# A change to a kernel

A Trainium2 kernel in Tile for eight cores. Each change is traced through the code before it is run; then its result is given, and at the end why.

## The inputs

From the reference program:

~~~python
D_MODEL = 1024
BATCH = 1
SEQ = 4096
DEPTH = 1
CHUNK = 64
EPS = 1e-6
DN_HEADS = 4
DN_HEAD_DIM = 128
DN_WIDTH = DN_HEADS * DN_HEAD_DIM
CONV_K = 4
SW_HEADS = 8
SW_KV_HEADS = 2
SW_GROUP = SW_HEADS // SW_KV_HEADS
SW_HEAD_DIM = 64
SW_WIDTH = SW_HEADS * SW_HEAD_DIM
SW_KV_WIDTH = SW_KV_HEADS * SW_HEAD_DIM
WINDOW = 128
WINDOW_CHUNKS = WINDOW // CHUNK
ROPE_THETA = 10000.0
D_MIX = DN_WIDTH + SW_WIDTH
IN_SPLITS = (DN_WIDTH, DN_WIDTH, DN_WIDTH, DN_WIDTH, DN_HEADS, DN_HEADS,
             SW_WIDTH, SW_KV_WIDTH, SW_KV_WIDTH, SW_WIDTH)
IN_COLS = int(sum(IN_SPLITS))
IN_OFFSETS = [int(o) for o in np.cumsum(IN_SPLITS)[:-1]]
kernel_name = "hybrid_gated_deltanet_swa_sink_sandwich"
_drawn_inputs = setup_float32
def setup_float32(seed: int = 0) -> dict:
    key = jax.random.key(0)
    ks = jax.random.split(key, 12)
    x = jax.random.normal(ks[0], (BATCH, SEQ, D_MODEL), jnp.float32)
    pre_norm_w = 1.0 + 0.05 * jax.random.normal(ks[1], (DEPTH, D_MODEL), jnp.float32)
    w_in = jax.random.normal(ks[2], (DEPTH, D_MODEL, IN_COLS), jnp.float32) * D_MODEL ** -0.5
    conv_w = jax.random.normal(ks[3], (DEPTH, CONV_K, 3 * DN_WIDTH), jnp.float32) * CONV_K ** -0.5
    a_init = jax.random.uniform(ks[4], (DEPTH, DN_HEADS), jnp.float32, 1.0, 16.0)
    dn_a_log = jnp.log(a_init)
    dt = jnp.exp(jax.random.uniform(ks[5], (DEPTH, DN_HEADS), jnp.float32,
                                    np.log(1e-3), np.log(1e-1)))
    dn_dt_bias = dt + jnp.log(-jnp.expm1(-dt))
    dn_out_norm_w = 1.0 + 0.05 * jax.random.normal(ks[6], (DEPTH, DN_HEAD_DIM), jnp.float32)
    sw_sinks = 0.5 * jax.random.normal(ks[7], (DEPTH, SW_HEADS), jnp.float32)
    w_out = jax.random.normal(ks[8], (DEPTH, D_MIX, D_MODEL), jnp.float32) * D_MIX ** -0.5
    post_norm_w = 1.0 + 0.05 * jax.random.normal(ks[9], (DEPTH, D_MODEL), jnp.float32)
    return {"x": x, "pre_norm_w": pre_norm_w, "w_in": w_in, "conv_w": conv_w,
            "dn_a_log": dn_a_log, "dn_dt_bias": dn_dt_bias, "dn_out_norm_w": dn_out_norm_w,
            "sw_sinks": sw_sinks, "w_out": w_out, "post_norm_w": post_norm_w}
def setup_float32(seed=0):
    import zlib
    import numpy as np
    out = dict(_drawn_inputs(seed))
    spreads = {}
    factors = {'sw_sinks': 64.0}
    for name, (base, spread) in spreads.items():
        noise = np.random.default_rng([zlib.crc32(name.encode()), seed]).standard_normal(out[name].shape)
        drawn = base * np.exp(spread * noise) if base else spread * noise
        out[name] = __import__('jax').numpy.asarray(drawn.astype(out[name].dtype))
    for name, factor in factors.items():
        out[name] = (out[name] * factor).astype(out[name].dtype)
    return out
def setup_inputs():
    return {k: jnp.asarray(v).astype(jnp.bfloat16) for k, v in setup_float32(0).items()}
~~~

## The kernel

This version passes the check below. Lines that stand in the diff are not repeated here, as marked.

~~~python
from contextlib import ExitStack
import numpy as np
from concourse import bass, mybir
from concourse.replica_groups import get_cc_xor_peer_info
BF = mybir.dt.bfloat16
F32 = mybir.dt.float32
A = mybir.AluOpType
AF = mybir.ActivationFunctionType
AX = mybir.AxisListType
T = 256
NW = 2
HALO = 64
W0 = 3
D = 1024
NEG = -1.0e30
LEVELS = ((1, 2), (2, 8), (8, 32), (32, 128))
C_Q, C_K, C_V, C_ZA, C_BA, C_QB, C_KB, C_VB, C_ZB = 0, 512, 1024, 1536, 2048, 2056, 2568, 2696, 2824
ALL = [list(range(8))]
def input_shard_spec():
    return {}
def _const_f32():
    i = np.arange(128)
    tri = (i[:, None] <= i[None, :]).astype(np.float32)
    ones = np.ones((128, 128), np.float32)
    return np.concatenate([tri, ones], 1)
def _const_misc():
    i = np.arange(128)
    j, k = i[:, None], i[None, :]
    cols = [np.eye(128), np.where(j > k, NEG, 0.0)]
    for b, big in LEVELS:
        cols.append(((j // big == k // big) & (j // b < k // b)).astype(np.float32))
    rot = np.zeros((64, 64))
    for a in range(32):
        rot[a, a + 32] = -1.0
        rot[a + 32, a] = 1.0
    for g in range(2):
        dup = np.zeros((128, 128))
        dup[g * 64 + (i % 64), i] = 1.0
        r = np.zeros((128, 128))
        r[g * 64:(g + 1) * 64, :] = np.concatenate([rot.T, rot.T], 1)
        cols += [dup, r]
    rf = np.zeros((128, 128))
    rf[:64, :64] = rot.T
    rf[64:, 64:] = rot.T
    cols.append(rf)
    cols.append(np.ones((128, 128)))
    return np.concatenate(cols, 1).astype(np.float32)
def _const_trig():
    pos = np.arange(-HALO, 4096, dtype=np.float64)
    p = np.arange(128) % 32
    ang = (10000.0 ** (-p * 2.0 / 64.0))[:, None] * pos[None, :]
    return np.stack([np.cos(ang), np.sin(ang)], 1).astype(np.float32)
def kernel(tc, ins, outs):
    nc = tc.nc
    with ExitStack() as es:
        _body(tc, nc, es, ins, outs)
# ... lines 57 to 69 stand in the diff
    sets = {0: "natural_log_exp_and_others", 1: "silu_and_others"}
    def _after(late, early):
        tc.add_manual_dep(late.ins, early.ins.name, mybir.DependencyInfo(mybir.DependencyClass.NoSync, mybir.DependencyReason.DATA), reason="act table")
    def act(out_, in_, func, grp=0, **kw):
        G = groups
        if grp != G["id"]:
            G["id"] = grp
            G["prev"], G["cur"] = G["cur"], []
            G["load"] = ACT.preload_act_table_set(sets[grp % 2])
            for p_ in G["prev"]:
                _after(G["load"], p_)
        r_ = ACT.activation(out_, in_, func, **kw)
        _after(r_, G["load"])
        G["cur"].append(r_)
        return r_
    cur = {"g": 0}
    def lx(out_, in_, func, **kw):
# ... lines 87 to 95 stand in the diff
            SP.dma_start(out=h[:], in_=x[0, bass.ds(pid * T + (t0 - HALO), HALO), :])
        return h, m
    xt = {0: load_x(0)}
    t_f = nc.inline_tensor(_const_f32(), name="c_f32")
    t_m = nc.inline_tensor(_const_misc(), name="c_misc")
    t_t = nc.inline_tensor(_const_trig(), name="c_trig")
    first = np.zeros((8, 128, 1), np.float32)
    first[1:] = 1.0
    t_h = nc.inline_tensor(first, name="c_first")
    fm = np.zeros((8, 1, 128), np.float32)
    fm[0, 0, :64] = NEG
    t_fm = nc.inline_tensor(fm, name="c_fm")
    W = cst.tile([128, 8, 3336], BF, name="W")
    wv = w_in[0].rearrange("(k p) c -> p k c", p=128)
    def load_w(c0, c1):
        SP.dma_start(out=W[:, :, c0:c1], in_=wv[:, :, c0:c1])
    load_w(C_K, C_K + 256)
    load_w(C_K + 256, C_V)
    cf = cst.tile([128, 256], F32, name="cf")
    SP.dma_start(out=cf[:], in_=t_f[:, :])
    tri, ones_f = cf[:, 0:128], cf[:, 128:256]
    nm = 12
    cm = cst.tile([128, nm, 128], BF, name="cm")
    POOL.dma_start(out=cm[:].rearrange("p a b -> p (a b)"), in_=t_m[:, :])
    ident, negm = cm[:, 0, :], cm[:, 1, :]
    lvm = [cm[:, 2 + i, :] for i in range(4)]
    dup = [(cm[:, 6 + 2 * g, :], cm[:, 7 + 2 * g, :]) for g in range(2)]
    rfull = cm[:, 10, :]
    ones_b = cm[:, 11, :]
    hm = cst.tile([64, 1], F32, name="hm")
    SP.dma_start(out=hm[:], in_=t_h[bass.ds(pid, 1), 0:64, :].rearrange("a p f -> p (a f)"))
    fmf = cst.tile([1, 128], F32, name="fmf")
    SP.dma_start(out=fmf[:], in_=t_fm[bass.ds(pid, 1), :, :].rearrange("a p f -> p (a f)"))
    fmb = cst.tile([1, 128], BF, name="fmb")
    DVE.tensor_copy(fmb[:], fmf[:])
    trig = []
    for w in range(NW):
        tb = wk.tile([128, 2, HALO + T], BF, name="trb", bufs=2)
        POOL.dma_start(out=tb[:], in_=t_t[:, :, bass.ds(pid * T + w * 8 * T, HALO + T)])
        trig.append(tb)
    vec = cst.tile([64, 128], BF, name="vec")
    DVE.memset(vec[:], 0)
    SP.dma_start(out=vec[0:8, :], in_=ins["pre_norm_w"][0, :].rearrange("(k p) -> k p", p=128))
    SP.dma_start(out=vec[8:56, :], in_=ins["conv_w"][0, :, :].rearrange("i (c p) -> (i c) p", p=128))
    SP.dma_start(out=vec[56:57, :], in_=ins["dn_out_norm_w"][:, :])
    pv = ptile([128, 64], BF)
    PE.transpose(pv[:], vec[:], ident[0:64, 0:64])
    vecT = cst.tile([128, 64], F32, name="vecT")
    DVE.tensor_copy(vecT[:], pv[:])
    wpre, cw, wn = vecT[:, 0:8], vecT[:, 8:56], vecT[:, 56:57]
    sk = cst.tile([128, 4], BF, name="sk")
    for hh in range(2):
        SP.dma_start(out=sk[hh * 64:(hh + 1) * 64, :], in_=ins["sw_sinks"][0:1, :].rearrange("a (p h) -> a p h", h=2)[0, :, hh].partition_broadcast(64))
    ab = cst.tile([128, 8], BF, name="ab")
    SP.dma_start(out=ab[:, 0:4], in_=ins["dn_a_log"][0, :].partition_broadcast(128))
    SP.dma_start(out=ab[:, 4:8], in_=ins["dn_dt_bias"][0, :].partition_broadcast(128))
    sink = cst.tile([128, 4], F32, name="sink")
    DVE.tensor_copy(sink[:], sk[:])
    dtb = cst.tile([128, 4], F32, name="dtb")
    DVE.tensor_copy(dtb[:], ab[:, 4:8])
    nea = cst.tile([128, 4], F32, name="nea")
    act(nea[:], ab[:, 0:4], AF.Exp, grp=0)
    DVE.tensor_scalar(out=nea[:], in0=nea[:], scalar1=-1.0, scalar2=None, op0=A.mult)
    epc = cst.tile([128, 4], F32, name="epc")
    DVE.memset(epc[:, 0:1], 1e-6)
    DVE.memset(epc[:, 1:2], 1.28e-10)
    DVE.memset(epc[:, 2:3], 1.0)
    eps6, epso, one = epc[:, 0:1], epc[:, 1:2], epc[:, 2:3]
    xt[1] = load_x(1)
    for c0, c1 in ((C_Q, C_K), (C_V, C_ZA), (C_BA, C_BA + 8), (C_ZA, C_BA), (C_ZB, 3336), (C_QB, C_ZB)):
        load_w(c0, c1)
    wpost = cst.tile([128, D], BF, name="wpost")
    SP.dma_start(out=wpost[:], in_=ins["post_norm_w"][0, :].partition_broadcast(128))
    ev = cst.tile([128, 9, 1024], BF, name="ev")
    DVE.memset(ev[:, 0, 0:512], 0)
    qbd = [cst.tile([128, NC, 2, 64], BF, name=f"qbd{i}") for i in range(2)]
    for t_ in qbd:
        DVE.memset(t_[:], 0)
    diag = cst.tile([128, 12, 4, 128], BF, name="diag")
    for ct in (4, 5, 6, 7, 0, 1, 2, 3, 8, 9, 10, 11):
        POOL.tensor_tensor(out=diag[:, ct], in0=ident.unsqueeze(1).to_broadcast([128, 4, 128]),
                           in1=cw.rearrange("p (i c) -> p c i", c=12)[:, ct, :].unsqueeze(2).to_broadcast([128, 4, 128]), op=A.mult)
    def rstd_of(ss, np_, scale):
        l = wk.tile([128, 1], F32, name="rl", bufs=4)
        lx(l[0:np_, :], ss, AF.Ln, scale=scale, bias=eps6[0:np_, :])
        r = wk.tile([128, 1], F32, name="rr", bufs=4)
        lx(r[0:np_, :], l[0:np_, :], AF.Exp, scale=-0.5)
        return r
    st = [dict() for _ in range(NW)]
    def front_x(w):
        S = st[w]
# ... lines 187 to 226 stand in the diff
        za = wk.tile([128, 4, T], BF, name="za", bufs=2)
        zb = wk.tile([128, 4, T], BF, name="zb", bufs=2)
        S["za"], S["zb"] = za, zb
        for c0, z in ((C_ZA, za), (C_ZB, zb)):
# ... lines 231 to 278 stand in the diff
                if firstc:
                    PE.matmul(ps[:, c, :], lhsT=ones_b[0:1, :], rhs=fmb[:], start=False, stop=True)
            mx = wk.tile([128, NC], F32, name="mx", bufs=2)
            DVE.tensor_reduce(out=mx[:], in_=ps[:], op=A.max, axis=AX.X)
            skc = sink[:, p4:p4 + 1].to_broadcast([128, NC])
# ... lines 284 to 324 stand in the diff
                PE.matmul(ps[:, h * NU + u:h * NU + u + 1], lhsT=ksq[:, h, u * 128:(u + 1) * 128], rhs=ones_b[:, 0:1], start=True, stop=True)
        z = wk.tile([128, 2, 4, NU], F32, name="z")
        pmv = pm[:, 0:8 * NU].rearrange("p (u a h) -> p a h u", u=NU, a=2)
        DVE.tensor_tensor(out=z[:, 0], in0=pmv[:, 1], in1=dtb[:].unsqueeze(2).to_broadcast([128, 4, NU]), op=A.add)
        DVE.tensor_scalar(out=z[:, 1], in0=pmv[:, 0], scalar1=-1.0, scalar2=None, op0=A.mult)
        e = wk.tile([128, 2, 4, NU], F32, name="e")
        DVE.scalar_tensor_tensor(out=e[:], in0=z[:], scalar=-1.0, in1=z[:], op0=A.mult, op1=A.max)
        lx(e[:], e[:], AF.Exp, scale=-1.0)
        lx(e[:], e[:], AF.Ln, bias=one)
        sp = wk.tile([128, 2, 4, NU], F32, name="sp")
        DVE.scalar_tensor_tensor(out=sp[:], in0=z[:], scalar=0.0, in1=e[:], op0=A.max, op1=A.add)
        g = wk.tile([128, 4, NU], F32, name="g")
        DVE.tensor_tensor(out=g[:], in0=sp[:, 0], in1=nea[:].unsqueeze(2).to_broadcast([128, 4, NU]), op=A.mult)
        ls = wk.tile([128, NT], F32, name="ls")
        lx(ls[:], ps[:, 0:NT], AF.Ln, bias=eps6)
        lc = wk.tile([128, NT], F32, name="lc")
# ... lines 341 to 346 stand in the diff
        PE.matmul(pg[:, 32:32 + NT], lhsT=ones_f, rhs=gf, start=True, stop=True)
        eG = wk.tile([128, NT], F32, name="eG")
        lx(eG[:], pg[:, 0:NT], AF.Exp)
        gl = wk.tile([128, NT], F32, name="gl")
        lx(gl[:], pg[:, 32:32 + NT], AF.Exp)
        bj = wk.tile([128, NT], F32, name="bj")
        DVE.tensor_tensor(out=bj[:], in0=pg[:, 0:NT], in1=lc[:], op=A.add)
        DVE.tensor_scalar(out=bj[:], in0=bj[:], scalar1=-1.0, scalar2=None, op0=A.mult)
        ct = wk.tile([128, NT], F32, name="ct")
        DVE.tensor_tensor(out=ct[:], in0=pg[:, 32:32 + NT], in1=bj[:], op=A.add)
# ... lines 357 to 362 stand in the diff
        KQ, VT = S["KQ"], S["VT"]
        pk = ptile([128, NT, 128], BF)
        pv_ = ptile([128, NT, 128], BF)
# ... lines 366 to 371 stand in the diff
        ke = wk.tile([128, NT, 128], BF, name="ke", bufs=1)
        kt = wk.tile([128, NT, 128], BF, name="kt")
        vp = wk.tile([128, NT, 128], BF, name="vp")
        def bc(t):
            return t[:].unsqueeze(2).to_broadcast([128, NT, 128])
        DVE.tensor_tensor(out=ke[:], in0=pk[:], in1=bc(S["eG"]), op=A.mult)
# ... lines 378 to 390 stand in the diff
        for q in range(NT // 4):
            pg = ptile([128, 4, 128])
            for j in range(4):
# ... lines 394 to 403 stand in the diff
                h, u = divmod(n2 * 2 + j, NU)
                us = slice(u * 128, (u + 1) * 128)
# ... lines 406 to 411 stand in the diff
        S = st[w]
        UK = S["UK"]
        V = [None] * (NT // 4)
        VTr = [None] * (NT // 4)
        Um = []
        def mkum(l):
            um = wk.tile([128, NT, 128], BF, name="um", bufs=2)
            eng = POOL if l else DVE
            eng.tensor_tensor(out=um[:], in0=UK[:], in1=lvm[l].unsqueeze(1).to_broadcast([128, NT, 128]), op=A.mult)
            Um.append(um)
        mkum(0)
        mkum(1)
        ib = ident.unsqueeze(1).to_broadcast([128, 4, 128])
        def mm4(lhs, rhs):
            p = ptile([128, 4, 128])
            for j in range(4):
# ... lines 428 to 434 stand in the diff
            DVE.tensor_tensor(out=v[:], in0=ib, in1=Um[0][:, s, :], op=A.subtract)
            p = mm4(lambda j: Um[0][:, q * 4 + j, :], lambda j: ident)
# ... lines 437 to 464 stand in the diff
            p = mm4(lambda j: S["ke"][:, q * 4 + j, :], lambda j: V[q][:, j, :])
# ... lines 466 to 471 stand in the diff
        V, kcn, vp, kt, UQ, qe, gl = (S[k] for k in ("V", "kcn", "vp", "kt", "UQ", "qe", "gl"))
        ol = wk.tile([128, 4, T], BF, name="ol", bufs=2)
        qf = wk.tile([128, 4, T], BF, name="qf", bufs=2)
        snd = wk.tile([128, 2, 4, 128], BF, name="snd")
# ... lines 476 to 481 stand in the diff
                us = slice(u * 128, (u + 1) * 128)
                sp = SP_[h]
                pw = ptile([128, 2, 128])
                if u == 0:
                    PE.matmul(pw[:, 0, :], lhsT=V[q][:, j, :], rhs=vp[:, n, :], start=True, stop=True)
                    PE.matmul(pw[:, 1, :], lhsT=kcn[q][:, j, :], rhs=ident, start=True, stop=True)
                else:
# ... lines 489 to 496 stand in the diff
                    if lhs is not None:
                        PE.matmul(pq[:, a, :], lhsT=lhs, rhs=qe[:, n, :], start=True, stop=False)
                    PE.matmul(pq[:, a, :], lhsT=wt[:, a, :], rhs=UQ[:, n, :], start=lhs is None, stop=True)
                ACT.copy(ol[:, h, us], pq[:, 0, :])
                ACT.copy(qf[:, h, us], pq[:, 1, :])
                pn = ptile([128, 2, 128])
                PE.matmul(pn[:], lhsT=kt[:, n, :], rhs=wt[:], start=True, stop=True)
                sn = wk.tile([128, 2, 128], BF, name="sn", bufs=5)
                if u == 0:
                    DVE.tensor_copy(sn[:, 0, :], pn[:, 0, :])
                    DVE.scalar_tensor_tensor(out=sn[:, 1, :], in0=ident, scalar=gl[:, n:n + 1], in1=pn[:, 1, :], op0=A.mult, op1=A.add)
# ... lines 508 to 513 stand in the diff
            POOL.tensor_copy(snd[:, 0, h, :], SP_[h][:, 0, :])
        ACT.copy(snd[:, 1], pt[:])
    def exchange(w):
        S = st[w]
        with tc.collective(replica_groups=ALL, shared_outs=[ev[:, 1:9, :]], sems=1) as cc:
# ... lines 519 to 546 stand in the diff
            DVE.tensor_tensor(out=o[:], in0=p[:], in1=ol[:, hs, :], op=A.add)
# ... lines 548 to 561 stand in the diff
            ts_ = slice(t * 128, (t + 1) * 128)
            xr = wk.tile([128, D], BF, name="xn", bufs=2)
            ACT.dma_start(out=xr[:], in_=x[0, bass.ds(pid * T + (w * 8 * T + t * 128), 128), :])
            yo = wk.tile([128, D], BF, name="yo", bufs=2)
# ... lines 566 to 577 stand in the diff
            for c in range(2):
                cs = slice(c * 512, (c + 1) * 512)
# ... lines 580 to 585 stand in the diff
        with tc.collective(replica_groups=ALL, shared_outs=[land], sems=1, stream="out", alternate_barrier_sems=True) as cc:
            (recv,) = cc.sems
            for arm in tc.SwitchCoreId([mybir.EngineType.Pool, mybir.EngineType.SP], n=512):
                r = arm.logical % 8
                if r:
                    pi = get_cc_xor_peer_info(arm.logical, r, node_id_4=arm.node_id_4)
                    cc.remote_dma(land[r], yo[:], remote_sem=recv, pid=pi.peer_pid, routing_id=pi.peer_routing_id, dma_engine_mask=pi.peer_dma_mask)
                else:
                    cc.wait_entry_barrier(synchronizes=[])
                    tot = sum(get_cc_xor_peer_info(arm.logical + q, q, node_id_4=arm.node_id_4).peer_dma_mask.bit_count() for q in range(1, 8))
                    cc.wait_inc(recv, tot, acquire=[land])
                    for q in range(8):
# ... lines 598 to 629 stand in the diff
~~~

## The check

Each version is built for the chip and then run in the instruction-level simulator with its race detector on. The run must end, and the outputs must be finite and agree with the reference within bounds. A version can fail by a data race, a semaphore race, a deadlock, NaN or inf, wrong values, a read of memory that it has not written, or a refusal by the build. The simulator fills memory that was never written with NaN and refuses most reads of bytes that still belong to an earlier tile. Tile gives a tile its slot at its first write; tiles of one tag take their slots in the order in which the code first writes them, while other ready work may be reordered; a deadlock over slots is found when the kernel is built. The race detector takes semaphore waits and drains, with what follows from them, as order. Queue order serves between TensorE's matmuls and transposes, except in the row-tile case below; on another engine it does not order a compute instruction's write after an earlier compute instruction's read, whatever the distance. It also counts as data races, when nothing orders them, two engines on one PSUM bank and 32-partition quadrant, reads included; two matmuls from different row tiles of one tiling mode into one bank and quadrant; and two Pool instructions in which different Q7 cores both read or both write the same 16 partitions, the cores being counted from each operand's start partition. A wait on an engine's compute instruction covers its earlier compute instructions. Most reads of SBUF or PSUM bytes last written under another tensor's name are refused, padding included.

## Change 1, to the kernel above

~~~diff
--- before.py
+++ after.py
@@ -57,13 +57,50 @@
 def _body(tc, nc, es, ins, outs):
     cst = es.enter_context(tc.sbuf_pool(name="cst", bufs=1))
     wk = es.enter_context(tc.sbuf_pool(name="wk", bufs=1))
-    pj = es.enter_context(tc.psum_pool(name="pj", bufs=3))
-    pp = es.enter_context(tc.psum_pool(name="pp", bufs=5))
+    pools = {n: es.enter_context(tc.psum_pool(name="ps" + n, bufs=b)) for n, b in (("A", 3), ("B", 3), ("C", 2))}
     x, w_in = ins["x"], ins["w_in"]
     out = outs[0]
-    PE, ACT, DVE, POOL, SP = nc.tensor, nc.scalar, nc.vector, nc.gpsimd, nc.sync
-    def ptile(shape, dt=F32, tag="ps"):
-        return (pj if tag == "pj" else pp).tile(shape, dt, name=tag, tag=tag)
+    ACT, DVE, POOL, SP = nc.scalar, nc.vector, nc.gpsimd, nc.sync
+    clk = [0.0]
+    class _Tensor:
+        def _cost(self, o, rows):
+            n = 1
+            for d in o.shape[1:]:
+                n *= d
+            clk[0] += max(30.0, n * 0.52) * (4 if rows.dtype == F32 else 1)
+        def matmul(self, out_, lhsT, rhs, **kw):
+            self._cost(out_, lhsT)
+            return nc.tensor.matmul(out_, lhsT=lhsT, rhs=rhs, **kw)
+        def transpose(self, out_, in_, identity):
+            self._cost(out_, in_)
+            return nc.tensor.transpose(out_, in_, identity)
+    PE = _Tensor()
+    def ptile(shape, dt=F32, tag="A"):
+        return pools[tag].tile(shape, dt, name="ps" + tag, tag="ps" + tag)
+    def run(*gens):
+        live = [[0.0, g_] for g_ in gens]
+        for e_ in live:
+            e_[0] = clk[0]
+        while live:
+            pick = next((e_ for e_ in live if e_[0] <= clk[0]), None)
+            if pick is None:
+                pick = min(live, key=lambda e_: e_[0])
+                clk[0] = pick[0]
+            try:
+                lat = next(pick[1])
+                pick[0] = clk[0] + lat
+            except StopIteration:
+                live.remove(pick)
+    def seq(*gens):
+        for g_ in gens:
+            yield from g_
+    flags = set()
+    def wait_flag(f):
+        while f not in flags:
+            yield 300.0
+    def set_flag(f):
+        flags.add(f)
+        yield 0.0
     pid = nc.partition_id()
     NC = T // 64
     groups = {"id": -1, "prev": [], "cur": [], "load": None}
@@ -87,9 +124,10 @@
         return act(out_, in_, func, grp=cur["g"], **kw)
     def load_x(w):
         t0 = w * 8 * T
-        h = wk.tile([64, D], BF, name="xh")
-        m = wk.tile([128, T // 128, D], BF, name="xm")
-        SP.dma_start(out=m[:], in_=x[0, bass.ds(pid * T + t0, T), :].rearrange("(t p) d -> p t d", p=128))
+        h = wk.tile([64, D], BF, name="xh", bufs=2)
+        m = [wk.tile([128, D], BF, name="yo" if w else "xn", bufs=2) for _ in range(T // 128)]
+        for t in range(T // 128):
+            SP.dma_start(out=m[t][:], in_=x[0, bass.ds(pid * T + (t0 + t * 128), 128), :])
         if w == 0:
             SP.dma_start(out=h[:], in_=x[0, bass.ds((pid * T + (4096 - HALO)) % 4096, HALO), :])
         else:
@@ -187,40 +225,61 @@
         hT = wk.tile([128, 8, HALO + T], BF, name="hT", bufs=2)
         S["hT"] = hT
         h, m = xt[w]
-        for src, np_, off in ((h[:], 64, 0),) + tuple((m[:, t, :], 128, HALO + t * 128) for t in range(T // 128)):
-            xn = wk.tile([128, D], BF, name="xn", bufs=2)
+        for src, np_, off in tuple((m[t][:], 128, HALO + t * 128) for t in range(T // 128)) + ((h[:], 64, 0),):
+            junk = wk.tile([128, D], BF, name="snd")
             ss = wk.tile([128, 1], F32, name="ss", bufs=4)
-            ACT.activation(xn[0:np_, :], src, AF.Square, accum_out=ss[0:np_, :])
+            ACT.activation(junk[0:np_, :], src, AF.Square, accum_out=ss[0:np_, :])
             r = rstd_of(ss[0:np_, :], np_, 1.0 / D)
             if off == 0 and w == 0:
                 DVE.tensor_scalar(out=r[0:64, :], in0=r[0:64, :], scalar1=hm[:], scalar2=None, op0=A.mult)
-            DVE.tensor_scalar(out=xn[0:np_, :], in0=src, scalar1=r[0:np_, :], scalar2=None, op0=A.mult)
+            DVE.tensor_scalar(out=src, in0=src, scalar1=r[0:np_, :], scalar2=None, op0=A.mult)
             p = ptile([128, 8, 128], BF)
             for k in range(8):
-                PE.transpose(p[:, k, 0:np_], xn[0:np_, k * 128:(k + 1) * 128], ident[0:np_, 0:np_])
+                PE.transpose(p[:, k, 0:np_], src[:, k * 128:(k + 1) * 128], ident[0:np_, 0:np_])
             DVE.tensor_tensor(out=hT[:, :, off:off + np_], in0=p[:, :, 0:np_], in1=wpre.unsqueeze(2).to_broadcast([128, 8, np_]), op=A.mult)
-    def proj(hT, c0, lo, n, tag="pj"):
+    def proj(hT, c0, lo, n, tag="B"):
         p = ptile([128, 512], F32, tag)
         for k in range(8):
             PE.matmul(p[:, 0:n], lhsT=W[:, k, c0:c0 + 128], rhs=hT[:, k, lo:lo + n], start=(k == 0), stop=(k == 7))
         return p
-    def front_dn(w):
+    def front_dn(w, raw):
         S = st[w]
         hT = S["hT"]
-        KQ = wk.tile([128, 4, 2, T], BF, name="KQ")
-        VT = wk.tile([128, 4, T], BF, name="VT")
+        KQ = wk.tile([128, 4, 2, T], BF, name="KQ", bufs=2)
+        VT = wk.tile([128, 4, T], BF, name="VT", bufs=2)
         S["KQ"], S["VT"] = KQ, VT
+        def conv(item):
+            ct, kind, h, xs = item
+            pc = ptile([128, 512], F32, "C")
+            for i in range(4):
+                PE.matmul(pc[:, 0:T], lhsT=diag[:, ct, i, :], rhs=xs[:, i:i + T], start=(i == 0), stop=(i == 3))
+            dst = VT[:, h, :] if kind == 2 else KQ[:, h, kind, :]
+            if raw:
+                (DVE.tensor_copy if h % 2 else ACT.copy)(dst, pc[:, 0:T])
+            else:
+                lx(dst, pc[:, 0:T], AF.Silu)
+        pend = []
         for c0, kind in ((C_K, 0), (C_Q, 1), (C_V, 2)):
             for h in range(4):
                 p = proj(hT, c0 + h * 128, HALO - 3, T + 3)
                 xs = wk.tile([128, T + 4], BF, name="xs", bufs=3)
                 (ACT.copy if h % 2 else DVE.tensor_copy)(xs[:, 0:T + 3], p[:, 0:T + 3])
-                ct = (c0 + h * 128) // 128
-                pc = ptile([128, 512])
-                for i in range(4):
-                    PE.matmul(pc[:, 0:T], lhsT=diag[:, ct, i, :], rhs=xs[:, i:i + T], start=(i == 0), stop=(i == 3))
-                dst = VT[:, h, :] if kind == 2 else KQ[:, h, kind, :]
-                lx(dst, pc[:, 0:T], AF.Silu)
+                pend.append(((c0 + h * 128) // 128, kind, h, xs))
+                if len(pend) > 1:
+                    conv(pend.pop(0))
+                yield 0.0
+        conv(pend.pop(0))
+        yield 0.0
+    def silu_dn(w):
+        S = st[w]
+        for h in range(4):
+            kq = S["KQ"][:, h].rearrange("p a t -> p (a t)")
+            lx(kq, kq, AF.Silu)
+            yield 700.0
+        for h in range(0, 4, 2):
+            vt = S["VT"][:, h:h + 2, :]
+            lx(vt, vt, AF.Silu)
+            yield 700.0
     def front_z(w):
         S = st[w]
         hT = S["hT"]
@@ -231,48 +290,57 @@
             for h in range(4):
                 p = proj(hT, c0 + h * 128, HALO, T)
                 lx(z[:, h, :], p[:, 0:T], AF.Silu)
-    def front_sw(w):
+                yield 0.0
+    def front_sw(w, tag):
         S = st[w]
         hT, tb = S["hT"], trig[w]
         n = HALO + T
-        p = proj(hT, C_KB, 0, n)
+        p = proj(hT, C_KB, 0, n, tag)
         kc = wk.tile([128, 2, HALO + T], BF, name="kc", bufs=1)
         for cs in range(2):
             DVE.tensor_tensor(out=kc[:, cs, :], in0=p[:, 0:n], in1=tb[:, cs, :], op=A.mult)
+        yield 0.0
+        vb = wk.tile([128, NC, 128], BF, name="vb", bufs=2)
+        S["vb"] = vb
+        p = ptile([128, 512], F32, tag)
+        for c in range(NC):
+            for k in range(8):
+                PE.matmul(p[:, c * 128:(c + 1) * 128], lhsT=hT[:, k, c * 64:c * 64 + 128], rhs=W[:, k, C_VB:C_VB + 128], start=(k == 0), stop=(k == 7))
+        ACT.copy(vb[:].rearrange("p c d -> p (c d)"), p[:])
+        yield 0.0
         kr = wk.tile([128, 2, HALO + T], BF, name="kr", bufs=2)
         S["kr"] = kr
         for g in range(2):
             d, r = dup[g]
-            p = ptile([128, 512])
+            p = ptile([128, 512], F32, tag)
             PE.matmul(p[:, 0:n], lhsT=d, rhs=kc[:, 0, :], start=True, stop=False)
             PE.matmul(p[:, 0:n], lhsT=r, rhs=kc[:, 1, :], start=False, stop=True)
             ACT.copy(kr[:, g, :], p[:, 0:n])
-        vb = wk.tile([128, NC, 128], BF, name="vb", bufs=2)
-        S["vb"] = vb
-        p = ptile([128, 512], F32, "pj")
-        for c in range(NC):
-            for k in range(8):
-                PE.matmul(p[:, c * 128:(c + 1) * 128], lhsT=hT[:, k, c * 64:c * 64 + 128], rhs=W[:, k, C_VB:C_VB + 128], start=(k == 0), stop=(k == 7))
-        ACT.copy(vb[:].rearrange("p c d -> p (c d)"), p[:])
-    def swa(w):
-        S = st[w]
-        hT, tb, kr, vb, zb = S["hT"], trig[w], S["kr"], S["vb"], S["zb"]
-        ob = wk.tile([128, 4, T], BF, name="ob", bufs=2)
-        S["ob"] = ob
-        for p4 in range(4):
+            yield 0.0
+        S["ob"] = wk.tile([128, 4, T], BF, name="ob", bufs=2)
+        flags.add(("sw", w))
+    def swa_lane(w, lane):
+        yield from wait_flag(("sw", w))
+        S = st[w]
+        hT, tb, kr, vb, zb, ob = S["hT"], trig[w], S["kr"], S["vb"], S["zb"], S["ob"]
+        tag = "BC"[lane]
+        R = 1800.0
+        for p4 in (lane, lane + 2):
             g = p4 // 2
-            p = proj(hT, C_QB + p4 * 128, HALO, T)
-            qc = wk.tile([128, 2, T], BF, name="qc")
+            p = proj(hT, C_QB + p4 * 128, HALO, T, tag)
+            qc = wk.tile([128, 2, T], BF, name="qc", bufs=2)
             for cs in range(2):
                 DVE.tensor_tensor(out=qc[:, cs, :], in0=p[:, 0:T], in1=tb[:, cs, HALO:HALO + T], op=A.mult)
-            p2 = ptile([128, T])
+            yield R
+            p2 = ptile([128, T], F32, tag)
             PE.matmul(p2[:], lhsT=ident, rhs=qc[:, 0, :], start=True, stop=False)
             PE.matmul(p2[:], lhsT=rfull, rhs=qc[:, 1, :], start=False, stop=True)
-            qb_ = qbd[p4 % 2]
+            qb_ = qbd[lane]
             for hh in range(2):
                 sl = slice(hh * 64, hh * 64 + 64)
                 ACT.copy(qb_[sl, :, hh, :], p2[sl].rearrange("p (c t) -> p c t", t=64))
-            ps = ptile([128, NC, 128])
+            yield R
+            ps = ptile([128, NC, 128], F32, tag)
             for c in range(NC):
                 firstc = w == 0 and c == 0
                 PE.matmul(ps[:, c, :], lhsT=qb_[:, c].rearrange("p h t -> p (h t)"), rhs=kr[:, g, c * 64:c * 64 + 128], start=True, stop=not firstc)
@@ -284,41 +352,46 @@
             nmx = wk.tile([128, NC], F32, name="nmx", bufs=2)
             DVE.scalar_tensor_tensor(out=nmx[:], in0=mx[:], scalar=0.125, in1=skc, op0=A.mult, op1=A.max)
             DVE.tensor_scalar(out=nmx[:], in0=nmx[:], scalar1=-1.0, scalar2=None, op0=A.mult)
+            yield 600.0
             pe = wk.tile([128, NC, 128], BF, name="pe", bufs=2)
             sm = wk.tile([128, NC], F32, name="sm", bufs=2)
             for c in range(NC):
                 lx(pe[:, c, :], ps[:, c, :], AF.Exp, scale=0.125, bias=nmx[:, c:c + 1], accum_out=sm[:, c:c + 1])
             es_ = wk.tile([128, NC], F32, name="es_", bufs=2)
             lx(es_[:], nmx[:], AF.Exp, bias=sink[:, p4:p4 + 1])
+            yield 600.0
             DVE.tensor_tensor(out=es_[:], in0=es_[:], in1=sm[:], op=A.add)
             ri = wk.tile([128, NC], F32, name="ri", bufs=2)
             DVE.reciprocal(ri[:], es_[:])
             POOL.tensor_tensor(out=pe[:], in0=pe[:], in1=ri[:].unsqueeze(2).to_broadcast([128, NC, 128]), op=A.mult)
-            pt = ptile([128, NC, 2, 64], BF)
+            yield 3000.0
+            pt = ptile([128, NC, 2, 64], BF, tag)
             for c in range(NC):
                 PE.transpose(pt[:, c].rearrange("p h t -> p (h t)"), pe[:, c, :], ident)
             pT = wk.tile([128, NC, 2, 64], BF, name="pT", bufs=2)
             ACT.copy(pT[:].rearrange("p a h t -> p (a h t)"), pt[:].rearrange("p a h t -> p (a h t)"))
+            yield R
             for hh in range(2):
-                po = ptile([128, NC, 64])
+                po = ptile([128, NC, 64], F32, tag)
                 sl = slice(hh * 64, hh * 64 + 64)
                 for c in range(NC):
                     PE.matmul(po[sl, c, :], lhsT=vb[:, c, g * 64:(g + 1) * 64], rhs=pT[:, c, hh, :], start=True, stop=True)
                 DVE.tensor_tensor(out=ob[sl, p4, :].rearrange("p (c t) -> p c t", t=64), in0=po[sl], in1=zb[sl, p4, :].rearrange("p (c t) -> p c t", t=64), op=A.mult)
+            yield 0.0
     NU = T // 128
     NT = 4 * NU
     def dn_gates(w):
         S = st[w]
         hT, KQ = S["hT"], S["KQ"]
-        ksq = wk.tile([128, 4, T], BF, name="ksq")
+        ksq = wk.tile([128, 4, T], BF, name="um", bufs=2)
         qsq = wk.tile([128, 4, T], BF, name="qsq", bufs=2)
         S["qsq"] = qsq
-        for h in range(4):
-            POOL.tensor_tensor(out=ksq[:, h], in0=KQ[:, h, 0], in1=KQ[:, h, 0], op=A.mult)
+        DVE.tensor_tensor(out=ksq[:], in0=KQ[:, :, 0], in1=KQ[:, :, 0], op=A.mult)
         pm = ptile([128, 64])
         for u in range(NU):
             for k in range(8):
                 PE.matmul(pm[:, u * 8:u * 8 + 8], lhsT=hT[:, k, HALO + u * 128:HALO + (u + 1) * 128], rhs=W[:, k, C_BA:C_BA + 8], start=(k == 0), stop=(k == 7))
+        yield 0.0
         ps = ptile([128, 64])
         for h in range(4):
             for u in range(NU):
@@ -341,6 +414,7 @@
         DVE.tensor_tensor(out=lc[:], in0=sp[:, 1].rearrange("p h u -> p (h u)"), in1=ls[:], op=A.add)
         vs = wk.tile([128, NT], F32, name="vs")
         lx(vs[:], ls[:], AF.Exp, scale=0.5)
+        yield 3500.0
         pg = ptile([128, 64])
         gf = g[:].rearrange("p h u -> p (h u)")
         PE.matmul(pg[:, 0:NT], lhsT=tri, rhs=gf, start=True, stop=True)
@@ -357,6 +431,7 @@
         lx(ct[:], ct[:], AF.Exp)
         for h in range(4):
             POOL.tensor_tensor(out=qsq[:, h], in0=KQ[:, h, 1], in1=KQ[:, h, 1], op=A.mult)
+        yield 0.0
         S.update(g=g, vs=vs, eG=eG, gl=gl, bj=bj, ct=ct)
     def dn_tok(w):
         S = st[w]
@@ -366,6 +441,7 @@
         for h in range(4):
             for u in range(NU):
                 PE.transpose(pk[:, h * NU + u, :], KQ[:, h, 0, u * 128:(u + 1) * 128], ident)
+        yield 0.0
         for h in range(4):
             for u in range(NU):
                 PE.transpose(pv_[:, h * NU + u, :], VT[:, h, u * 128:(u + 1) * 128], ident)
@@ -378,13 +454,14 @@
         DVE.tensor_tensor(out=kt[:], in0=pk[:], in1=bc(S["ct"]), op=A.mult)
         DVE.tensor_tensor(out=vp[:], in0=pv_[:], in1=bc(S["vs"]), op=A.mult)
         S.update(ke=ke, kt=kt, vp=vp)
+        yield 0.0
     def dn_intra(w):
         S = st[w]
         KQ, g, bj = S["KQ"], S["g"], S["bj"]
-        EG = wk.tile([128, NT, 128], BF, name="EG", bufs=2)
+        EG = wk.tile([128, NT, 128], BF, name="EG")
         DC = wk.tile([128, NT, 128], BF, name="DC", bufs=1)
         UK = wk.tile([128, NT, 128], BF, name="UK")
-        UQ = wk.tile([128, NT, 128], BF, name="UQ", bufs=2)
+        UQ = wk.tile([128, NT, 128], BF, name="UQ")
         qe = EG
         S.update(UK=UK, UQ=UQ, qe=qe)
         gf = g[:].rearrange("p h u -> p (h u)")
@@ -394,10 +471,13 @@
                 n = q * 4 + j
                 PE.matmul(pg[:, j, :], lhsT=gf[:, n:n + 1].to_broadcast([128, 128]), rhs=tri, start=(j == 0), stop=True, skip_group_check=True)
             lx(EG[:, q * 4:q * 4 + 4, :], pg[:], AF.Exp)
+            yield 800.0
             PE.matmul(pg[:], lhsT=ident, rhs=negm.unsqueeze(1).to_broadcast([128, 4, 128]), start=False, stop=True, skip_group_check=True)
             for j in range(4):
                 n = q * 4 + j
                 lx(DC[:, n, :], pg[:, j, :], AF.Exp, bias=bj[:, n:n + 1])
+            yield 0.0
+        flags.add(("intra", w))
         for n2 in range(NT // 2):
             pk = ptile([128, 2, 2, 128])
             for j in range(2):
@@ -406,6 +486,7 @@
                 PE.matmul(pk[:, j], lhsT=KQ[:, h, 0, us], rhs=KQ[:, h, :, us], start=True, stop=True)
             for a, ua in enumerate((UK, UQ)):
                 DVE.tensor_tensor(out=ua[:, n2 * 2:n2 * 2 + 2, :], in0=pk[:, :, a], in1=DC[:, n2 * 2:n2 * 2 + 2, :], op=A.mult)
+            yield 0.0
         for h in range(4):
             DVE.tensor_tensor(out=qe[:, h * NU:(h + 1) * NU, :], in0=KQ[:, h, 1, :].rearrange("p (u t) -> p u t", t=128), in1=EG[:, h * NU:(h + 1) * NU, :], op=A.mult)
     def dn_inv(w):
@@ -428,7 +509,7 @@
                 PE.matmul(p[:, j, :], lhsT=lhs(j), rhs=rhs(j), start=True, stop=True)
             return p
         def newt():
-            return wk.tile([128, 4, 128], BF, name="vv", bufs=8)
+            return wk.tile([128, 4, 128], BF, name="vv", bufs=10)
         for q in range(NT // 4):
             s = slice(q * 4, q * 4 + 4)
             v = newt()
@@ -437,28 +518,34 @@
             vt = newt()
             DVE.tensor_tensor(out=vt[:], in0=ib, in1=p[:], op=A.subtract)
             V[q], VTr[q] = v, vt
+            yield 0.0
         for l in range(1, 4):
             if l > 1:
                 mkum(l)
-            for q in range(NT // 4):
-                v, vt = V[q], VTr[q]
-                p = mm4(lambda j: Um[l][:, q * 4 + j, :], lambda j: vt[:, j, :])
-                xn = newt()
-                ACT.mul(xn[:], p[:], -1.0)
-                zc = v
-                for _ in range(3):
-                    p = mm4(lambda j: xn[:, j, :], lambda j: zc[:, j, :])
+            NQ = range(NT // 4)
+            xn, zc = [None] * len(NQ), list(V)
+            for q in NQ:
+                p = mm4(lambda j: Um[l][:, q * 4 + j, :], lambda j: VTr[q][:, j, :])
+                xn[q] = newt()
+                ACT.mul(xn[q][:], p[:], -1.0)
+                yield 350.0
+            for _ in range(3):
+                for q in NQ:
+                    p = mm4(lambda j: xn[q][:, j, :], lambda j: zc[q][:, j, :])
                     zn = newt()
-                    DVE.tensor_tensor(out=zn[:], in0=p[:], in1=v[:], op=A.add)
-                    zc = zn
-                V[q] = zc
+                    DVE.tensor_tensor(out=zn[:], in0=p[:], in1=V[q][:], op=A.add)
+                    zc[q] = zn
+                    yield 350.0
+            for q in NQ:
+                V[q] = zc[q]
                 if l < 3:
                     pt = ptile([128, 4, 128], BF)
                     for j in range(4):
-                        PE.transpose(pt[:, j, :], zc[:, j, :], ident)
+                        PE.transpose(pt[:, j, :], zc[q][:, j, :], ident)
                     vt = newt()
                     ACT.copy(vt[:], pt[:])
                     VTr[q] = vt
+                    yield 350.0
         S["V"] = V
         kcn = []
         for q in range(NT // 4):
@@ -466,6 +553,7 @@
             kc = wk.tile([128, 4, 128], BF, name="kcn", bufs=2)
             ACT.mul(kc[:], p[:], -1.0)
             kcn.append(kc)
+            yield 0.0
         S["kcn"] = kcn
     def dn_scan(w):
         S = st[w]
@@ -476,6 +564,7 @@
         S.update(ol=ol, qf=qf, snd=snd)
         SP_ = [None] * 4
         for u in range(NU):
+            wts = [None] * 4
             for h in range(4):
                 n = h * NU + u
                 q, j = divmod(n, 4)
@@ -489,8 +578,14 @@
                     PE.matmul(pw[:, 0, :], lhsT=V[q][:, j, :], rhs=vp[:, n, :], start=True, stop=False)
                     PE.matmul(pw[:, 0, :], lhsT=kcn[q][:, j, :], rhs=sp[:, 0, :], start=False, stop=True)
                     PE.matmul(pw[:, 1, :], lhsT=kcn[q][:, j, :], rhs=sp[:, 1, :], start=True, stop=True)
-                wt = wk.tile([128, 2, 128], BF, name="wt", bufs=3)
+                wt = wk.tile([128, 2, 128], BF, name="wt", bufs=5)
                 ACT.copy(wt[:], pw[:])
+                wts[h] = wt
+                yield 200.0
+            for h in range(4):
+                n = h * NU + u
+                us = slice(u * 128, (u + 1) * 128)
+                sp, wt = SP_[h], wts[h]
                 pq = ptile([128, 2, 128])
                 for a in range(2):
                     lhs = None if (u == 0 and a == 0) else (ident if u == 0 else sp[:, a, :])
@@ -508,6 +603,7 @@
                 else:
                     DVE.scalar_tensor_tensor(out=sn[:], in0=sp[:], scalar=gl[:, n:n + 1], in1=pn[:], op0=A.mult, op1=A.add)
                 SP_[h] = sn
+                yield 200.0
         pt = ptile([128, 4, 128], BF)
         for h in range(4):
             PE.transpose(pt[:, h, :], SP_[h][:, 1, :], ident)
@@ -519,28 +615,29 @@
             (recv,) = cc.sems
             inc = cc.remote_dma_broadcast_einops(ev[:, 1:9, :], S["snd"][:].rearrange("p a h e -> p (a h e)"), remote_sem=recv, repeat="R p f -> S p R f")
             cc.wait_inc(recv, inc, acquire=[ev[:, 1:9, :]])
-    def chain(w):
+    def chain(w, tag="B"):
         S = st[w]
         for r in range(8):
-            p = ptile([128, 512])
+            p = ptile([128, 512], F32, tag)
             PE.matmul(p[:], lhsT=ident, rhs=ev[:, r + 1, 0:512], start=True, stop=True, skip_group_check=True)
             for h in range(4):
                 hs = slice(h * 128, (h + 1) * 128)
                 PE.matmul(p[:, hs], lhsT=ev[:, r + 1, 512 + h * 128:512 + (h + 1) * 128], rhs=ev[:, r, hs], start=False, stop=True, skip_group_check=True)
             ACT.copy(ev[:, r + 1, 0:512], p[:])
+            yield 900.0
         si = wk.tile([128, 4, 128], BF, name="si")
         DVE.tensor_copy(si[:].rearrange("p h e -> p (h e)"), ev[:, bass.ds(pid, 1), 0:512].rearrange("p a f -> p (a f)"))
         if w + 1 < NW:
             POOL.tensor_copy(ev[:, 0, 0:512], ev[:, 8, 0:512])
         S["si"] = si
-    def dn_out(w):
+    def dn_out(w, tag="B"):
         S = st[w]
         ol, qf, si, za, qsq = (S[k] for k in ("ol", "qf", "si", "za", "qsq"))
         oa = wk.tile([128, 4, T], BF, name="oa")
         S["oa"] = oa
         for hp in range(2):
             hs = slice(hp * 2, hp * 2 + 2)
-            p = ptile([128, 2, T])
+            p = ptile([128, 2, T], F32, tag)
             for j in range(2):
                 PE.matmul(p[:, j, :], lhsT=si[:, hp * 2 + j, :], rhs=qf[:, hp * 2 + j, :], start=True, stop=True)
             o = wk.tile([128, 2, T], BF, name="o")
@@ -548,14 +645,16 @@
             o2 = wk.tile([128, 2, T], BF, name="o2")
             ACT.activation(o2[:], o[:], AF.Square, scale=float(128.0 ** -0.5))
             DVE.scalar_tensor_tensor(out=o2[:], in0=qsq[:, hs, :], scalar=1.28e-4, in1=o2[:], op0=A.mult, op1=A.add)
-            pr = ptile([128, 2, T])
+            yield 1800.0
+            pr = ptile([128, 2, T], F32, tag)
             PE.matmul(pr[:], lhsT=ones_b, rhs=o2[:], start=True, stop=True)
             lx(pr[:], pr[:], AF.Ln, bias=epso)
             rs = wk.tile([128, 2, T], BF, name="rs")
             lx(rs[:], pr[:], AF.Exp, scale=-0.5)
             DVE.scalar_tensor_tensor(out=o[:], in0=o[:], scalar=wn, in1=rs[:], op0=A.mult, op1=A.mult)
             DVE.tensor_tensor(out=oa[:, hs, :], in0=o[:], in1=za[:, hs, :], op=A.mult)
-    def outproj(w):
+            yield 0.0
+    def outproj(w, tag="B"):
         S = st[w]
         oa, ob = S["oa"], S["ob"]
         for t in range(NU):
@@ -566,12 +665,13 @@
             ps = []
             ss = wk.tile([128, 2], F32, name="ss2", bufs=4)
             for c in range(2):
-                p = ptile([128, 512], F32, "pj")
+                p = ptile([128, 512], F32, tag)
                 for k in range(8):
                     src = ob if k >= 4 else oa
                     PE.matmul(p[:], lhsT=src[:, k % 4, ts_], rhs=W[:, k, c * 512:(c + 1) * 512], start=(k == 0), stop=(k == 7))
                 ACT.activation(yo[:, c * 512:(c + 1) * 512], p[:], AF.Square, accum_out=ss[:, c:c + 1])
                 ps.append(p)
+                yield 0.0
             s1 = wk.tile([128, 1], F32, name="s1", bufs=4)
             DVE.tensor_tensor(out=s1[:], in0=ss[:, 0:1], in1=ss[:, 1:2], op=A.add)
             r = rstd_of(s1[:], 128, 1.0 / D)
@@ -580,6 +680,7 @@
                 DVE.scalar_tensor_tensor(out=yo[:, cs], in0=ps[c][:], scalar=r[:], in1=wpost[:, cs], op0=A.mult, op1=A.mult)
                 DVE.tensor_tensor(out=yo[:, cs], in0=yo[:, cs], in1=xr[:, cs], op=A.add)
             emit_out(w, t, yo)
+            yield 0.0
     eo = nc.dram_tensor("eo_land", [NW * NU, 8, 128, D], BF)
     def emit_out(w, t, yo):
         land = eo[w * NU + t]
@@ -598,32 +699,30 @@
                         t0 = w * 8 * T + q * T + t * 128
                         SP.dma_start(out=out[0, t0:t0 + 128, :], in_=yo[:] if q == 0 else land[q])
     def dn_mid(w):
-        dn_gates(w)
-        dn_tok(w)
-        dn_intra(w)
-        dn_inv(w)
-        dn_scan(w)
+        yield from dn_gates(w)
+        yield from dn_tok(w)
+        yield from dn_intra(w)
+        yield from dn_inv(w)
+        yield from dn_scan(w)
         exchange(w)
+    def grp(k):
+        cur["g"] = k
+        yield 0.0
+    def tail0():
+        yield 9000.0
+        yield from chain(0, "B")
+        yield from dn_out(0, "B")
+        yield from outproj(0, "B")
     front_x(0)
     front_x(1)
     cur["g"] = 1
-    front_dn(0)
+    run(front_dn(0, False))
     cur["g"] = 2
-    dn_mid(0)
-    cur["g"] = 3
-    front_dn(1)
-    front_z(0)
-    front_z(1)
+    run(dn_mid(0), seq(front_dn(1, True), wait_flag(("intra", 0)), grp(3), silu_dn(1), front_z(0), front_z(1)))
     SP.dma_start(out=W[:, :, 0:D], in_=ins["w_out"][0].rearrange("(k p) c -> p k c", p=128))
     cur["g"] = 4
-    chain(0)
-    dn_mid(1)
-    front_sw(0)
-    swa(0)
-    dn_out(0)
-    outproj(0)
-    front_sw(1)
-    swa(1)
-    chain(1)
-    dn_out(1)
-    outproj(1)
+    run(dn_mid(1), seq(front_sw(0, "B"), swa_lane(0, 0), tail0()), swa_lane(0, 1))
+    run(seq(front_sw(1, "C"), swa_lane(1, 0)), swa_lane(1, 1))
+    run(chain(1, "A"))
+    run(dn_out(1, "A"))
+    run(outproj(1, "B"))
~~~

### Trace

1. The diff, in order.
 - Pools: `pj` (3) and `pp` (5) become A (3), B (3), C (2), 8 banks either way. `PE` becomes a wrapper that adds an estimated cost to `clk`. `run` picks generators by ready time; `seq` and the flags join them.
 - `load_x`: `xm` goes. Window 0 uses tag `xn`, window 1 tag `yo`; `xh` gets 2 buffers.
 - `front_x`: junk goes into tag `snd`, and scaling is in place in `src`.
 - `front_dn`: KQ and VT get 2 buffers, conv lags by one item, and raw copies are followed by `silu_dn` in place.
 - SWA becomes two lanes on B and C, with `qc` at 2 buffers.
 - Gates: `ksq` moves to tag `um`. EG and UQ drop to 1 buffer, `vv` is 10, `wt` is 5.
 - Inverse and scan are interleaved with yields. `chain`, `dn_out` and `outproj` take a tag.
 - Driver: `chain(0)` moves from before `dn_mid(1)` into `tail0`, beside it.

2. Is space in question? `xh` +2048, `xm` -4096, KQ +4096, VT +2048, `qc` +1024, `ksq` -2048, EG -2048, UQ -2048, `vv` +2048, `wt` +1024: net +2048 bytes per partition. The full total cannot be formed from the printed lines.

3. `front_x`. `junk` is 2048 B, as is `snd`, and nobody reads it. `src` is fully loaded by DMA, read by Square, then overwritten by VectorE. These accesses are to tiles that Tile tracks, and `PE.transpose(... src ...)` follows the write. `xr` and `yo` are new tiles written by DMA and ACT before they are read.

4. Can the PSUM tags deadlock? In the interleaved runs stream A belongs to `dn_mid` alone: `pm`, `ps`, `pg` are three at most; `pk`, `pv_` two; `pw`, `pq`, `pn` three. On C a lane holds one or two tiles, each released by its last reader. `outproj` holds two of B. No cycle appears.

5. `vv` with 10: in the last round of a level the live tiles are V 2, xn 2, old zc 2, and one new, so 7 or 8 fit. `sn` 5: four states plus one new; old `sp` is freed by the update. `wt` 5: four held in `wts`, plus one.

6. Activation group: `wait_flag(("intra", 0))` comes before `grp(3)`. After that flag `dn_inv` and `dn_scan` print only `ACT.mul` and `ACT.copy`, no `lx`, so the Exp calls keep group 2. The raw conv calls no `lx`. `W[:, :, 0:D]` is overwritten after the whole run, when `front_dn(1)` has read columns 0..1023.

7. `ev`. `exchange(0)` fills `ev[:, 1:9]` with window 0's states. `chain(0)` reads and updates them. `exchange(1)`, at the end of `dn_mid(1)`, overwrites the same `ev[:, 1:9]`. The old driver called `chain(0)` first. In the new one, is any flag between them? `tail0` has only `yield 9000.0`; `dn_mid` calls `exchange(w)` with no `wait_flag`. Tile takes dependencies in traced order, so the order rests on the `clk` arithmetic, which is fixed at build time.

8. That arithmetic, with M = `dn_mid(1)`, S = the seq, L = lane 1, clock from 0; M is first in the list and wins whenever it is ready. A 128-column bf16 matmul costs 66.6, 256 columns 133, 512 columns 266; an fp32 one costs four times as much.
 - M: 16×30 = 480, then 240, to 720, then waits until 4220. S: K projection 1331 to 2051, V 2130 to 4181, first dup 333 to 4514.
 - M: 240, tok 1065, q=0 fp32 matmuls 1065, to 6884, ready 7684. S: second dup 333, sets ("sw", 0), first Q projection 1065, to 8282, ready 10082.
 - M: 266 + 1065 to 9613, ready 10413. L: projection to 10678. M: 266, four n2 trips of 266, two inverse starts, then level 1's first step, to about 12807.

9. Middle: each M step in the levels is 266 + 350, with 10, 10 and 8 steps. S waits 1800, 1800, 600, 600, 3000, 1800 per p4 trip. Tracing the picks, S's first scores are near 14873, its first `po` near 21472, and its second projection ends near 23069. Its second scores come near 26998, transposes near 31531, and last `po` ends near 33927. M finishes level 3 near 32561 and `kcn` near 33093.

10. Last: S's lane ends and `tail0` starts at about 34060, so its 9000 runs until about 43060. M's scan is in its first u=0 loop there, ready about 34593 for the second. Four trips of 333 + 200 lead to 36725; u=1 adds 4×(200 + 200) to 38325 and 4×(399 + 200) to 40721. The final transposes add 266, to 40987. Lane 1's last `po` can add at most 266, so about 41250.

11. So `exchange(1)` is traced at about 41000 to 41250, and `chain(0)` first runs at about 43060, some 1800 later. A slip of the hand count by a few hundred does not reverse that. To be safe all eight trips of `chain(0)`, about 1432 each, would also have to come before the exchange, which needs another 11000.

12. Consequence: `exchange(1)` replaces window 0's summaries unread. `chain(0)` then composes window 1's summaries from the zero `ev[:, 0]`, and takes its `si` from them. It also writes `ev[:, r + 1, 0:512]` in place and copies `ev[:, 8]` to `ev[:, 0]`. `chain(1)` then starts from that copy and adds onto already composed states. Both windows get wrong `si`. All bytes are written and the accesses follow Tile's dependencies, so neither a race nor NaN follows from this.

13. Could the bound hide it? `si` enters `dn_out` through `PE.matmul(p[:, j, :], lhsT=si...` and is added to `ol`, followed by normalisation. With dt down to 1e-3 some heads may keep their state for many tokens, so a visible error is expected, though decay in other heads softens it.

14. Weighing: the printed slots, tags and activation groups close. The misplaced exchange is fixed by the build's own clock, so it occurs on every schedule. The forecast is finite but wrong values; the remaining doubt is the hand-run clock and the size of the error.

Verdict before the run: it gives wrong values (chance of passing: 12 in 100).

### Result

The version was refused by the build.

~~~text
ValueError: Not enough space for pool "wk" with 118.21875 kb per partition, max_allocated=0 in MemoryType.SB. There was 116.25 kb per partition left
Pool allocated at kernel.py:75
~~~

## Trying a fix

The build asks 118.21875 kb for pool "wk" and had 116.25, so 1.96875 kb (2016 bytes) must go. Per partition the diff adds `xh` 2048, `KQ` 4096, `VT` 2048, `qc` 1024, `vv` 2048, `wt` 1024, and drops `xm` 4096 and 2048 each of `ksq`, `EG`, `UQ`: net +2048. The passing version thus needed 116.21875. The line that goes too far is the second `xh` buffer, held for life though read only in `front_x`. Tag `um` has two 2048-byte slots, idle until `dn_gates(0)`; both halos fit there, removing 4096 bytes while both windows still load early. Steps 7 to 12 give a second fault that the refusal hides: `exchange(1)` is traced before `chain(0)`. It needs a flag set after that chain.

~~~diff
--- before.py
+++ after.py
@@ -125,5 +125,5 @@
     def load_x(w):
         t0 = w * 8 * T
-        h = wk.tile([64, D], BF, name="xh", bufs=2)
+        h = wk.tile([64, D], BF, name="um", bufs=2)
         m = [wk.tile([128, D], BF, name="yo" if w else "xn", bufs=2) for _ in range(T // 128)]
         for t in range(T // 128):
@@ -705,4 +705,6 @@
         yield from dn_inv(w)
         yield from dn_scan(w)
+        if w:
+            yield from wait_flag(("chain", w - 1))
         exchange(w)
     def grp(k):
@@ -712,4 +714,5 @@
         yield 9000.0
         yield from chain(0, "B")
+        yield from set_flag(("chain", 0))
         yield from dn_out(0, "B")
         yield from outproj(0, "B")
~~~

The pool falls to 114.21875 kb against 116.25. Both halos are last read in `front_x`, before `ksq` takes a `um` slot, so no slot cycle appears. The flag puts all eight trips of `chain(0)` and the copy to `ev[:, 0]` before `exchange(1)`. The waiting generator yields 300.0, so `run` still moves the seq that holds `tail0`. What remains is a fault in left-out lines or in the new interleaving, which the refusal kept from running; a pass is likelier. Chance of passing: 84 in 100.

The patched version passed the check.

The pass confirms that the patched pool fits and builds; the patched version was not run on a chip. Moving the halos to `um` cures the refusal and gives up no early load; returning `xh` to one buffer would also free 2048 bytes. The second `xh` buffer is not by itself the line that goes too far: the excess is the sum of all the changed sizes, and taking back any one growth of 2048 bytes or more would meet the limit. The flag keeps `exchange(1)` behind `chain(0)`, so it gives up the freedom to trace that exchange sooner. No run tested that hunk alone, so its need rests on the trace.

## Why change 1 failed

The build sizes `wk` statically: each tag takes its `bufs` times its largest tile's bytes, whatever is live at run time, and the whole pool must fit the space left after `cst`. That it must fit comes from the message; the sizes come from the code. Before the change only 32 bytes of spare room protected these lines. For the second fault the rule is that Tile takes dependencies in traced order, so `chain(0)` must be traced before `exchange(1)` overwrites `ev[:, 1:9]`.

On a chip. The build refuses this version, so no program exists and nothing reaches a chip.

The trace in hindsight. Step 2 went wrong. It found the right growth, "net +2048 bytes per partition", then closed on "The full total cannot be formed from the printed lines." It can: the lines marked as left out stand in the diff, so every `wk.tile` and `cst.tile` is printed. With each buffer rounded up to 32 bytes, the `wk` tiles add up to 121056 bytes and the `cst` tiles to 93792 bytes (91.59 KiB). The Trainium skill's SBUF page gives about 208 KiB usable per partition, which leaves about 116.4 KiB for `wk`, less than the 118.22 needed. The message's 116.25 is about 0.16 KiB lower still, a difference the printed code does not explain.

Step 14 did not return to the space question, and its forecast of finite but wrong values was false for this version, which the build refused. Steps 7 to 12 describe a different fault: `chain(0)` traced after `exchange(1)`. The build stopped first, so that fault was not run in this version. The patched version passed with a flag that fixes the order, which agrees with those steps but does not prove the clock arithmetic.

To carry over. When a change retunes many `bufs` counts with a net growth of any size, add up every tile of the pools in bytes, including those printed only in the diff, and compare with the usable space per partition.
